# A change to a kernel

A Trainium2 kernel in raw Bass. Each change is traced through the code before it is run; then its result is given, and at the end why.

## The inputs

From the reference program:

~~~python
D_MODEL = 1024
BATCH = 1
SEQ = 512
DEPTH = 1
DEC_BATCH = 8
DEC_SEQ = 1
PAST_LEN = 4096
PAGE_SIZE = 128
CHUNK = 128
A_HEADS = 8
A_HEAD_DIM = D_MODEL // A_HEADS
A_WIDTH = A_HEADS * A_HEAD_DIM
B_HEAD_DIM = 64
B_HEADS = D_MODEL // B_HEAD_DIM
B_WIDTH = B_HEADS * B_HEAD_DIM
W_LORA = 64
A_LORA = 64
G_LORA = 128
SHIFT_WIDTH = 3 * B_WIDTH + W_LORA + A_LORA + G_LORA
OFF_U = 0
OFF_V = A_WIDTH
OFF_SHIFT = 2 * A_WIDTH
OFF_GATE_A = OFF_SHIFT + SHIFT_WIDTH
OFF_GATE_B = OFF_GATE_A + D_MODEL
IN_COLS = OFF_GATE_B + D_MODEL
N_GROUPS = 4
EXPERTS_PER_GROUP = 8
N_EXPERTS = N_GROUPS * EXPERTS_PER_GROUP
TOP_K = 2
D_EXPERT = 256
RMS_EPS = 1e-6
LN_EPS = 1e-5
GN_EPS = 64e-5
kernel_name = 'hybrid_sgu_rwkv7_hmoe_step'
~~~

The reference program's inputs, by name, type and shape:

~~~text
x_prompt: float32 [1, 512, 1024]
x_sample: float32 [8, 1, 1024]
state_wkv: float32 [1, 8, 16, 64, 64]
state_shift: float32 [1, 8, 3328]
norm_mix_w: float32 [1, 1024]
w_in: float32 [1, 1024, 7424]
sgu_ln_w: float32 [1, 8, 128]
sgu_ln_b: float32 [1, 8, 128]
sgu_w_s: float32 [1, 8, 128, 128]
sgu_b: float32 [1, 8, 128]
rwkv_mu: float32 [1, 3328]
w_lora_up: float32 [1, 64, 1024]
w_bias: float32 [1, 1024]
a_lora_up: float32 [1, 64, 1024]
a_bias: float32 [1, 1024]
g_lora_up: float32 [1, 128, 1024]
k_k: float32 [1, 1024]
k_a: float32 [1, 1024]
r_k: float32 [1, 16, 64]
lnx_w: float32 [1, 16, 64]
lnx_b: float32 [1, 16, 64]
proj_a: float32 [1, 1024, 1024]
proj_b: float32 [1, 1024, 1024]
w_out: float32 [1, 1024, 1024]
norm_ffn_w: float32 [1, 1024]
router_group: float32 [1, 1024, 4]
router_group_bias: float32 [1, 4]
router_expert: float32 [1, 1024, 32]
router_expert_bias: float32 [1, 32]
moe_w_gate: float32 [1, 32, 1024, 256]
moe_w_up: float32 [1, 32, 1024, 256]
moe_w_down: float32 [1, 32, 256, 1024]
norm_final_w: float32 [1024]
~~~

## The kernel

This version passes the check below. Parts that the changes do not touch are left out, as marked.

~~~python
import math
from collections import namedtuple
from contextlib import ExitStack
import concourse.bass as bass
from concourse import mybir
F32 = mybir.dt.float32
I32 = mybir.dt.int32
ALU = mybir.AluOpType
ACT = mybir.ActivationFunctionType
AX = mybir.AxisListType
P = 128
D = 1024
NK = D // P
TP = 512
TS = 8
T = TP + TS
TH = T // 2
NT = TP // P
HD = 64
NP = D // P
CH = 64
# ... lines 22 to 26 left out
OFF_SHIFT = 2 * D
SHIFT = 3 * D + 256
NSH = SHIFT // P
OFF_GA = OFF_SHIFT + SHIFT
OFF_GB = OFF_GA + D
NE = 32
# ... lines 33 to 35 left out
CAP = P // 2
# ... lines 37 to 49 left out
RKV = (1, 0, 2)
# ... lines 51 to 54 left out
    def __init__(self, eng, sem, base=0):
        self.eng, self.sem, self.n, self.base = eng, sem, 0, base
# ... lines 57 to 70 left out
        step.did(eng.scalar_tensor_tensor(out=t, in0=t, scalar=-0.5, in1=x, op0=ALU.mult, op1=ALU.mult))
        step.wait()
        step.did(eng.scalar_tensor_tensor(out=y, in0=t, scalar=1.5, in1=y, op0=ALU.add, op1=ALU.mult))
# ... lines 74 to 79 left out
    start, rows = VEC[name]
# ... lines 81 to 83 left out
    def sem(name):
        sems.append(nc.alloc_semaphore(name))
        return sems[-1]
# ... lines 87 to 95 left out
        step.did(eng.affine_select(out=view, in_=view, compare_op=op, fill=fill, base=base,
                                   pattern=pattern, channel_multiplier=cm))
# ... lines 98 to 111 left out
        rows = m.causal[HD * half:HD * (half + 1), :]
# ... lines 113 to 132 left out
    step.did(eng.scalar_tensor_tensor(out=out, in0=diff[:, :], scalar=mu, in1=cols[:, 1:T + 1],
                                      op0=ALU.mult, op1=ALU.add))
    step.wait()
def first_rows(eng, m, pair, own, sem):
    other = slice(HD, P) if own.start == 0 else slice(0, HD)
    which = own.start // HD
    first = m.cum[own, pair, 0:CH]
# ... lines 140 to 175 left out
    def do(ins):
        step.did(ins)
        step.wait()
# ... lines 179 to 187 left out
def product(eng, bank, w, x, first=True, last=True):
    for k in range(NK // 2):
        ins = eng.matmul(bank[:, 0:TH], w[:, k, :], x[:, k, :], start=(first and k == 0), stop=(last and k == NK // 2 - 1),
                         skip_group_check=True)
# ... lines 192 to 208 left out
def phase_inputs(nc, m, a):
    ctx, sb, ps, sem = open_phase(nc)
    with ctx:
# ... lines 212 to 214 left out
        before = [sb(f"rk_before{e}", [P, T]) for e in range(2)]
# ... lines 216 to 222 left out
        ms = sb("x_ms", [P, NT + 1])
# ... lines 224 to 227 left out
        rows = m.k_flat[:, 0:P]
# ... lines 229 to 309 left out
        def _(eng):
# ... lines 311 to 319 left out
            def load(s):
                first = OFF_SHIFT + RKV[s % 3] * D + s // 3 * 2 * P
# ... lines 322 to 340 left out
        def _(eng):
            def turn_x(at, j):
# ... lines 343 to 347 left out
                for h in range(2):
                    if at >= 2:
                        eng.wait_ge(s_xe, 2 * (at - 2) + h + 1)
                    for k in range(4):
                        kk = 4 * h + k
# ... lines 353 to 447 left out
        def _(eng):
# ... lines 449 to 465 left out
            def turned(s):
                eng.wait_ge(s_prod, 7 * s + 1)
                if s >= 2:
                    eng.wait_ge(s_mixed, 2 * (s - 2) + 2)
                eng.activation(cols[s % 2][0][:, late], bank_x[:, 0:TH], ACT.Copy).then_inc(s_t1, 1)
            for n in range(2):
                eng.wait_ge(s_lp, n + 1)
                eng.activation(split(xcols[:, n, 1:T + 1]), halves(psl[n]), ACT.Copy).then_inc(s_le, 1)
# ... lines 474 to 476 left out
                if n == 0:
                    eng.activation(m.lora_in[0:HD, :], xs[0:HD, 0, :], ACT.Tanh).then_inc(s_lora, 1)
                    eng.activation(m.lora_in[HD:P, :], xs[HD:P, 0, :], ACT.Copy).then_inc(s_lora, 1)
# ... lines 480 to 492 left out
            def kept_sums(p):
                eng.wait_ge(s_bo, p + 1)
                eng.activation(split(ta[p % 2][:, :]), halves(psz), ACT.Copy).then_inc(s_bo_read, 1)
# ... lines 496 to 521 left out
            def shifted(s, e):
                c = at_row(s % 3, s // 3 * 2 + e)
                mu, src = vec(m, "rwkv_mu")[:, c:c + 1], cols[s % 2][e]
# ... lines 525 to 531 left out
                eng.activation(before[e][:, 1:TP], src[:, 1:TP], ACT.Copy, scale=mu).then_inc(s_before, 1)
            def first_block(s):
                eng.wait_ge(s_prod, 7 * s + 3)
                eng.activation(cols[s % 2][0][:, early], bank_x[:, 0:TH], ACT.Copy).then_inc(s_xf, 1)
# ... lines 536 to 571 left out
        def _(eng):
            def root(first, last):
                at = slice(first, last)
                eng.wait_ge(s_sq, last)
                eng.tensor_scalar(ms[:, at], ms[:, at], 1.0 / D, RMS_EPS, ALU.mult, ALU.add).then_inc(s_ms, 1)
                eng.wait_ge(s_ms, 2 if first else 1)
                rsqrt(eng, Steps(eng, s_rstd, RSQRT_STEPS if first else 0), rstd[:, at], ms[:, at], half[:, at])
            def columns(at, j):
                n = P if j < NT else TS
                for h in range(2):
                    eng.wait_ge(s_xt, 2 * at + h + 1)
                    w = vec(m, "norm_mix_w")[:, 4 * h:4 * h + 4].unsqueeze(2).to_broadcast([P, 4, n])
                    src = psx[2 * (at % 2) + h][:, 0:4 * n].rearrange("p (k t) -> p k t", t=n)
                    eng.tensor_tensor(m.xT[:, 4 * h:4 * h + 4, j * P:j * P + n], src, w, ALU.mult).then_inc(s_xe, 1)
            eng.memset(ms[:, :], 1.0).then_inc(s_zero, 1)
# ... lines 587 to 764 left out
def load_uv(eng, m, a, slot, h):
    for n, off in enumerate((OFF_V, 0)):
        eng.dma_start(m.w_uv[:, slot, n], w_cols(a["w_in"], slice(h * P + off, h * P + off + P))).then_inc(m.s_uv[slot], 16)
def phase_chunks(nc, m, a):
    ctx, sb, ps, sem = open_phase(nc)
    with ctx:
# ... lines 771 to 792 left out
        s_mb, s_lk, s_nb, s_bkt, s_v_e, s_x1, s_z1, s_w_e, s_x_e, s_z_e, s_rh_e, s_u_e, s_y_e, s_st, s_s0 = \
            (pair_sems(n) for n in ("mb", "lk", "nb", "bkt", "v_e", "x1", "z1", "w_e", "x_e", "z_e", "rh_e", "u_e",
# ... lines 795 to 801 left out
        def b64(ap, at=0):
# ... lines 803 to 824 left out
        def _(eng):
# ... lines 826 to 840 left out
            def turn_x(c, g):
                eng.wait_ge(s_x1[g], c + 1)
                eng.wait_ge(s_mb[g], c + 1)
# ... lines 844 to 923 left out
            def new_y(c, g):
                mb = mbs[c % 2]
# ... lines 926 to 972 left out
        def _(eng):
# ... lines 974 to 981 left out
            for n, t in ((0, m.r), (2, m.k), (3, m.v), (4, m.kk), (5, m.br)):
                eng.activation(V[:, n, :].rearrange("p (b n) -> p b n", b=TS), t[:, :, TP:T].rearrange("p n b -> p b n"),
                               ACT.Copy).then_inc(s_lw, 1)
# ... lines 985 to 990 left out
            for c in range(NC):
                for g in range(G):
                    eng.wait_ge(s_zt[g], c + 1)
                    eng.activation(Z[:, grp(g), :], b64(bank[g][0]), ACT.Copy).then_inc(s_z1[g], 1)
                for g in range(G):
                    if c:
                        eng.wait_ge(s_st[g], c)
                        eng.wait_ge(s_y[g], c)
                        eng.activation(wv[lo, grp(g), 0, :], st[lo, grp(g), :], ACT.Copy).then_inc(s_s0[g], 1)
                for g in range(G):
                    eng.wait_ge(s_tk[g], c + 1)
                    eng.activation(bkt[:, grp(g), :], b4(bank[g][2]), ACT.Copy).then_inc(s_bkt[g], 1)
                eng.wait_ge(s_tb[1], c + 1)
                eng.activation(wv[hi, grp(1), 0, :], b64(bank[1][3])[hi], ACT.Copy).then_inc(s_v_e[1], 1)
                eng.activation(wv[lo, grp(1), 1, :], b64(bank[1][3])[lo], ACT.Copy).then_inc(s_v_e[1], 1)
                for lv in range(NL):
                    if lv < NL - 1:
                        for g in range(G):
                            eng.wait_ge(s_z[g], c * (NL - 1) + lv + 1)
                            eng.activation(Z[:, grp(g), :], b64(bank[g][2]), ACT.Copy).then_inc(s_z_e[g], 1)
                    if lv == 2:
                        for g in range(G):
                            eng.wait_ge(s_rhs[g], c + 1)
                            eng.activation(rh[:, grp(g), :], b64(bank[g][0]), ACT.Copy).then_inc(s_rh_e[g], 1)
                    for g in range(G):
                        eng.wait_ge(s_x[g], c * NL + lv + 1)
                        eng.activation(X[:, grp(g), :], b64(bank[g][3]), ACT.Copy).then_inc(s_x_e[g], 1)
                    if lv == 0 and c + 1 < NC:
                        exponentials(c + 1)
                    if lv == 3:
                        for g in range(G):
                            eng.wait_ge(s_ry[g], c + 1)
                            eng.activation(m.r[:, grp(g), tokens(c)], b64(bank[g][0], GP * HD), ACT.Copy).then_inc(s_rh_e[g], 1)
                for g in range(G):
                    eng.wait_ge(s_u[g], c + 1)
                    eng.activation(wv[lo, grp(g), 0, :], b64(bank[g][2])[lo], ACT.Copy).then_inc(s_u_e[g], 1)
            for g in range(G):
                eng.wait_ge(s_fin, g + 1)
                eng.activation(sto[:, grp(g), :], b4(bank[g][2])[0:HD], ACT.Copy).then_inc(s_sto, 1)
        @block.vector
        def _(eng):
            step = Steps(eng, s_step)
            def masked_n(c, g):
                eng.wait_ge(s_eo[g], c + 1)
                eng.tensor_tensor(mbs[c % 2][:, grp(g), :], b4(bank[g][0]),
                                  m.causal[:, :].unsqueeze(1).to_broadcast([P, GP, P]), ALU.mult).then_inc(s_mb[g], 1)
# ... lines 1037 to 1043 left out
            def new_state(c, g):
# ... lines 1045 to 1049 left out
                eng.tensor_tensor(st[:, grp(g), :], st[:, grp(g), :],
                                  running(c, CH, CH + 1)[:, grp(g), :].to_broadcast([P, GP, HD]), ALU.mult).then_inc(s_st[g], 1)
# ... lines 1052 to 1096 left out
        def _(eng):
            def with_diagonal(c, g):
                eng.wait_ge(s_mb[g], c + 1)
                eng.tensor_tensor(nb[:, grp(g), :], mbs[c % 2][:, grp(g), 0:CH],
                                  m.ident2[:, :].unsqueeze(1).to_broadcast([P, GP, CH]), ALU.add).then_inc(s_nb[g], 1)
# ... lines 1102 to 1104 left out
                eng.tensor_tensor(X[:, grp(g), :], nb[:, grp(g), :],
                                  m.levels[:, 0, :].unsqueeze(1).to_broadcast([P, GP, CH]), ALU.mult).then_inc(s_x1[g], 1)
# ... lines 1107 to 1155 left out
def phase_gating(nc, m, a):
    ctx, sb, ps, sem = open_phase(nc)
    with ctx:
# ... lines 1159 to 1197 left out
        def _(eng):
            for t, src in ((lnw, a["sgu_ln_w"]), (lnb, a["sgu_ln_b"])):
                eng.dma_start(t[:, :], row(src)).then_inc(s_row, 16)
# ... lines 1201 to 1219 left out
        def _(eng):
            def turn_v(h):
# ... lines 1222 to 1227 left out
                eng.transpose(psx[0:TS, 0:P], gv[:, h % 2, TP:T], m.ident[:, :]).then_inc(s_t, 1)
# ... lines 1229 to 1235 left out
            for h in range(NP + 1):
# ... lines 1237 to 1251 left out
                product(eng, bank_x, w.b21, x.a12, first=False).then_inc(m.s_hp, 1)
# ... lines 1253 to 1255 left out
                product(eng, bank_y, w.t3, x.s3, first=False, last=False).then_inc(m.s_hp, 1)
# ... lines 1257 to 1261 left out
                product(eng, bank_y, w.t4, x.a22, first=False).then_inc(m.s_hp, 1)
                eng.wait_ge(s_sum, sums + 3)
                product(eng, bank_w, w.b22, x.s4, first=False).then_inc(m.s_hp, 1)
# ... lines 1265 to 1290 left out
        def _(eng):
# ... lines 1292 to 1297 left out
            for h in range(NP + 1):
                func = ACT.Gelu_apprx_tanh if h < NP else ACT.Sigmoid
                eng.wait_ge(m.s_hp, 7 * h + 1)
                if 2 <= h < NP:
                    eng.wait_ge(s_t, h - 1)
                eng.activation(tile_a(h)[:, late], bank_x[:, 0:TH], ACT.Copy).then_inc(s_t1, 1)
# ... lines 1304 to 1312 left out
        def _(eng):
            step = Steps(eng, s_step)
            def do(ins):
                step.did(ins)
                step.wait()
# ... lines 1318 to 1337 left out
            def turned(c):
                return pst[:, c * P:(c + 1) * P] if c < NT else psx[0:TS, 0:P]
            def rows(c):
                return P if c < NT else TS
            def moments(h):
                eng.wait_ge(s_t, h + 1)
# ... lines 1344 to 1427 left out
def load_set(eng, m, a, i):
    kind, pair = GATES_AHEAD[i]
    stage_b, proj = pair >= NP // 2, kind == "branch"
    src = (a["proj_b"] if stage_b else a["proj_a"]) if proj else a["w_in"]
    first = (0 if proj else OFF_GB if stage_b else OFF_GA) + pair % (NP // 2) * 2 * P
    eng.dma_start(m.w_set[:, i % SETS], w_cols(src, slice(first, first + 2 * P))).then_inc(m.s_set[i % SETS], 16)
def phase_merge(nc, m, a):
    ctx, sb, ps, sem = open_phase(nc)
    with ctx:
# ... lines 1437 to 1449 left out
        turned, means, squares = psq[:, 0:HD], psq[:, HD:2 * HD], psq[:, 2 * HD:3 * HD]
        by_pair = lambda ap: ap.rearrange("p (n b) -> p n b", b=TS)
        (s_t1, s_sum, s_xg, s_xp, s_g, s_mul, s_mg, s_ws, s_m, s_yc, s_sq, s_v, s_var, s_l, s_og, s_ogs, s_ln, s_rs,
         s_yb, s_step, s_rows) = \
            (sem("m_" + n) for n in ("t1", "sum", "xg", "xp", "g", "mul", "mg", "ws", "m", "yc", "sq", "v", "var", "l",
                                     "og", "ogs", "ln", "rs", "yb", "step", "rows"))
        (s_yst, s_ysr, s_ms, s_ycs, s_sqs, s_vs, s_vars, s_lns, s_rss, s_ybs, s_cv, s_state) = \
            (sem("m_" + n) for n in ("yst", "ysr", "ms", "ycs", "sqs", "vs", "vars", "lns", "rss", "ybs", "cv", "state"))
# ... lines 1458 to 1501 left out
        def _(eng):
# ... lines 1503 to 1531 left out
            for i in range(1, n_sets):
# ... lines 1533 to 1557 left out
                product(eng, bank_x, w.b21, x.a12, first=False).then_inc(m.s_prod, 1)
# ... lines 1559 to 1563 left out
                product(eng, bank_y, w.t3, x.s3, first=False, last=False).then_inc(m.s_prod, 1)
# ... lines 1565 to 1574 left out
                product(eng, bank_y, w.t4, x.a22, first=False).then_inc(m.s_prod, 1)
# ... lines 1576 to 1580 left out
                product(eng, bank_w, w.b22, x.s4, first=False).then_inc(m.s_prod, 1)
# ... lines 1582 to 1589 left out
        def _(eng):
# ... lines 1591 to 1601 left out
            for i in range(1, n_sets):
# ... lines 1603 to 1610 left out
                eng.activation(dst[:, 0, late], bank_x[:, 0:TH], ACT.Copy).then_inc(s_t1, 1)
# ... lines 1612 to 1618 left out
                if p < NP:
# ... lines 1620 to 1622 left out
                    eng.activation(split(og[:, p % 3, :]), halves(psl), ACT.Copy).then_inc(s_og, 1)
                    eng.wait_ge(s_og, p + 1)
                    eng.activation(ogs[:, p, :], og[:, p % 3, TP:T], ACT.Copy).then_inc(s_ogs, 1)
# ... lines 1626 to 1640 left out
            def do(ins):
                step.did(ins)
                step.wait()
# ... lines 1644 to 1814 left out
    for n, src in enumerate((a["moe_w_gate"], a["moe_w_up"])):
# ... lines 1816 to 1822 left out
def phase_tail(nc, m, a):
    ctx, sb, ps, sem = open_phase(nc)
    NTT = NT + 1
    NL = NG + NE
    with ctx:
# ... lines 1828 to 1832 left out
        xn = sb("tl_xn", [P, NTT, D])
        ms = sb("tl_ms", [P, NTT])
# ... lines 1835 to 1847 left out
        member = sb("ro_member", [P, NTT, NE])
        rk = sb("ro_rk", [P, 2, NTT])
        gx = sb("ro_gx", [P, NTT, NG])
        need = sb("ro_need", [P, NE], I32)
# ... lines 1852 to 1861 left out
        xidx = sb("ex_xidx", [P, EXTRA + 1], I32)
        sidx = sb("ex_sidx", [P, NE + EXTRA], I32)
        gidx_now = sb("ex_gidx_now", [P, 1], I32)
# ... lines 1865 to 1870 stand in the diff
        psT = ps("tl_psT", [P, 2, 512])
        psC = ps("tl_psC", [P, 2, 512])
        psr, psl = psC[:, 0, :], psC[:, 1, :]
        pso = (psA, psB)
        psg = (psA[:, 0, :], psA[:, 1, :])
        psd = (psB[:, 0, :], psB[:, 1, :])
        psh = psr
        ranks_of = psl[:, 0:(NTT + 1) * NE].rearrange("p (t e) -> p t e", e=NE)
        totals = psl[:, NTT * NE:(NTT + 1) * NE]
        lists, lists_rs = psl[:, 256:256 + NE], psl[:, 256 + NE:256 + 2 * NE]
        lists_x, lists_x_rs = psl[:, 320:320 + EXTRA], psl[:, 320 + EXTRA:320 + 2 * EXTRA]
# ... lines 1882 to 1896 stand in the diff
        at_list_x = to_x.rearrange("p (c t q) -> p c t q", c=2, q=2 * EXTRA)
        as_slot = lambda flat: flat.rearrange("p (n k f) -> p n k f", n=2, f=DE)
# ... lines 1899 to 1906 left out
        square_out = {0: xn[:, 1, :], NT: xn[:, 1, :], 1: xn[:, 2, :], 2: xn[:, 3, :], 3: xnT_all[:, 0:D]}
        s_x = [sem(f"o_in{j}") for j in range(NTT)]
        s_tok = [sem(f"o_tok{j}") for j in range(NTT)]
        s_keep = [sem(f"o_keep{j}") for j in range(NTT)]
# ... lines 1911 to 1919 stand in the diff
            (sem("e_" + n) for n in ("list", "list_x", "t", "xgT", "gu", "sg", "h", "ht", "hte", "d", "yo", "now", "gate",
                                     "gu_free", "d_free"))
# ... lines 1922 to 1924 left out
        size = [P] * NT + [TS]
        order = (0, NT, 1, 2, 3)
        at = {j: i for i, j in enumerate(order)}
        nth_of = {j: i + 1 for i, j in enumerate(order)}
        groups = ((0, NT), (1, 2), (3,))
        halves_of = (slice(0, CAP), slice(CAP, P))
# ... lines 1931 to 1934 left out
        def passes(eng):
            eng.wait_ge(s_passes, 1)
            return eng.value_load(m.passes[0:1, 0:1], min_val=1, max_val=EXTRA)
        @code.sync
        def _(eng):
# ... lines 1940 to 1949 left out
            eng.wait_ge(s_xn, nth_of[1])
# ... lines 1951 to 1961 left out
            eng.wait_ge(s_xn, NTT)
# ... lines 1963 to 1996 left out
        def _(eng):
            eng.iota(pr[:, :], [[-1, NE]], base=NE, channel_multiplier=0, allow_small_or_imprecise_dtypes=True).then_inc(s_io, 1)
            eng.iota(nth[:, :], [[1, EXTRA]], base=0, channel_multiplier=0, allow_small_or_imprecise_dtypes=True).then_inc(s_io, 1)
            eng.iota(slots, [[1, CAP]], base=0, channel_multiplier=0, allow_small_or_imprecise_dtypes=True).then_inc(s_io, 1)
            for j, i in at.items():
                eng.iota(val[:, :, i], [[PITCH, 2]], base=j * P - EMPTY, channel_multiplier=1,
                         allow_small_or_imprecise_dtypes=True).then_inc(s_io, 1)
            eng.memset(xidx[:, :], EMPTY).then_inc(s_io, 1)
            for t in (oh, rk, top, logits, member, pg):
                eng.memset(t[tuple([slice(None)] * len(t.shape))], 0.0).then_inc(s_io, 1)
            def gather(p):
                eng.indirect_dma_start(out=xg[:, p % 2, :], out_offset=None, in_=m.d_tok,
                                       in_offset=bass.IndirectOffsetOnAxis(ap=gidx[:, p:p + 1], axis=0),
                                       bounds_check=T - 1, oob_is_err=False).then_inc(s_in[p % 2], 16)
# ... lines 2011 to 2015 left out
                eng.wait_ge(s_yo, k + 1)
                scatter(k % 2, sidx[:, k:k + 1])
# ... lines 2018 to 2026 stand in the diff
                eng.wait_ge(s_t, p + 1)
                if p + 2 <= NE // 2:
                    if p + 2 == NE // 2:
                        eng.wait_ge(s_list_x, 1)
                    gather(p + 2)
# ... lines 2032 to 2035 left out
            n = passes(eng)
            with eng.Fori(0, n) as q:
                eng.wait_ge(s_now, q * 2 + 1)
                eng.sem_inc(s_gate, 1)
                eng.indirect_dma_start(out=xg[0:CAP, 0, :], out_offset=None, in_=m.d_tok,
                                       in_offset=bass.IndirectOffsetOnAxis(ap=gidx_now[0:CAP, 0:1], axis=0),
                                       bounds_check=T - 1, oob_is_err=False).then_inc(s_in[0], 16)
                eng.wait_ge(s_now, q * 2 + 2)
# ... lines 2044 to 2050 stand in the diff
                w = w_parts[part]
                for h in range(2):
                    for k in range(NK // 2):
                        last = eng.matmul(pso[j % 2][:, h, :], m.mg[:, part * NK // 2 + k, j * P:(j + 1) * P],
                                          w[:, k, h * 512:(h + 1) * 512],
                                          start=(part == 0 and k == 0), stop=(part == 1 and k == NK // 2 - 1),
                                          skip_group_check=(j == 0))
                last.then_inc((s_lo, s_o)[part], 1)
            def out_sample():
                for part, w in enumerate(w_parts):
                    for k in range(NK // 2):
                        for q in range(4):
                            last = eng.matmul(psl[32 * q:32 * q + TS, 0:256], m.mg[:, part * NK // 2 + k, TP:T],
                                              w[:, k, q * 256:(q + 1) * 256], start=(part == 0 and k == 0),
                                              stop=(part == 1 and k == NK // 2 - 1), tile_position=(0, 32 * q),
                                              skip_group_check=True)
# ... lines 2067 to 2084 left out
            def scores(j):
# ... lines 2086 to 2090 left out
                for k in range(NK):
                    last = eng.matmul(psr[0:size[j], j * NL:(j + 1) * NL], xnT[:, j % 2, k, :] if j < NT else xnTs[:, k, :],
                                      m.rt[:, k, :], start=(k == 0), stop=(k == NK - 1))
                return last
            def rank_tile(j):
                n, i = size[j], at[j]
                return eng.matmul(ranks_of[:, i, :], m.below[0:n, :], member[0:n, i, :], start=(i == 0), stop=False,
                                  skip_group_check=True)
            def count_tile(j):
                n, i = size[j], at[j]
# ... lines 2101 to 2106 stand in the diff
                    for rows in halves_of:
                        last = eng.matmul(psl[rows, 256:256 + 2 * NE], at_slot[0:n, at[j], c, :], at_list[0:n, at[j], c, :],
                                          start=False, stop=False, skip_group_check=True)
# ... lines 2110 to 2129 left out
            eng.wait_ge(s_mb, 1)
            rank_tile(0)
            count_tile(0)
            rank_tile(NT).then_inc(s_rank, 1)
            scores(2).then_inc(s_r, 1)
            out_part(3, 1)
            eng.wait_ge(s_slot, 1)
            count_tile(NT)
            list_tile(0)
            list_tile(NT)
# ... lines 2140 to 2151 stand in the diff
            last.then_inc(s_listed, 1)
            eng.wait_ge(s_list, 2)
            count_tile(3).then_inc(s_tot, 1)
            def turn(at):
                for kk in range(NK):
                    last = eng.transpose(psT[:, kk // 4, (kk % 4) * P:(kk % 4 + 1) * P], xg[:, at, kk * P:(kk + 1) * P],
                                         m.ident[:, :])
                last.then_inc(s_t, 1)
            def gate_up(x, at, slots_of, out):
                w = m.wgu[x].rearrange("p n k (h f) -> p k n h f", h=2)
                for kk in range(NK):
                    for h, rows in enumerate(halves_of):
                        last = eng.matmul(psg[out][rows, 0:DE].rearrange("s (n f) -> s n f", n=2),
                                          xgT[:, at, kk, slots_of], w[:, kk, :, h, :], start=(kk == 0), stop=(kk == NK - 1))
# ... lines 2166 to 2168 left out
            def down(x, out):
                for kk in range(DE // P):
                    for h, rows in enumerate(halves_of):
                        last = eng.matmul(psd[out][rows, :], hT[:, out, kk, :], m.wd[x][:, kk, h * 512:(h + 1) * 512],
# ... lines 2173 to 2180 stand in the diff
                eng.wait_ge(s_hte, k + 1)
                eng.wait_ge(m.s_down[k % DOWNS], 16 * (k // DOWNS + 1))
                if k >= 2:
                    eng.wait_ge(s_yo, k - 1)
# ... lines 2185 to 2198 stand in the diff
                eng.wait_ge(s_h, k + 1)
                if k:
                    eng.wait_ge(s_hte, k)
                turn_h(k % 2)
                if k == 4:
                    eng.wait_ge(s_over, 1)
                    for j in range(NTT):
                        for c in range(2):
                            for rows in halves_of:
                                last = eng.matmul(psl[rows, 320:320 + 2 * EXTRA], at_slot_x[0:size[j], c, at[j], :],
                                                  at_list_x[0:size[j], c, at[j], :],
                                                  start=False, stop=False, skip_group_check=True)
                    last.then_inc(s_listed_x, 1)
            down_block(NE - 1)
            n = passes(eng)
            with eng.Fori(0, n) as q:
                eng.wait_ge(s_xgT, q * 2 + (NE + 2))
# ... lines 2216 to 2219 left out
                eng.wait_ge(s_hte, q + NE)
                turn_h(0)
                eng.wait_ge(s_hte, q + (NE + 1))
# ... lines 2223 to 2229 stand in the diff
                    eng.matmul(ps2[:, h, :], m.ident[:, :], fx[:, j, h * 512:(h + 1) * 512], start=True, stop=False,
                               skip_group_check=True)
            def combined(ps2, j):
                eng.wait_ge(s_fy[j], 16)
                for c in range(2):
                    for h in range(2):
                        last = eng.matmul(ps2[:, h, :], diag[:, j // 2, c, :], fy[j // 2][:, j % 2, c, h * 512:(h + 1) * 512],
                                          start=False, stop=(c == 1), skip_group_check=True)
# ... lines 2238 to 2240 left out
            kept(psA, 0)
            eng.wait_ge(s_xgT, n * 2 + (NE + 2))
            kept(psT, 2)
# ... lines 2244 to 2246 left out
        def _(eng):
            def square(j):
# ... lines 2249 to 2252 left out
                eng.activation(square_out[j][0:n, :], x2(j), ACT.Square, accum_out=ms[0:n, i - 1:i]).then_inc(s_sq, 1)
            def store(j):
                n, i = size[j], nth_of[j]
                eng.wait_ge(s_xn, i)
                eng.dma_start(m.d_tok[j * P:j * P + n, :], xn[0:n, j, :]).then_inc(s_tok[j], 16)
                eng.dma_start(m.d_x2[j * P:j * P + n, :], x2(j)).then_inc(s_keep[j], 16)
            def evacuate(j, half, s_from, s_to):
# ... lines 2260 to 2262 left out
                eng.activation(xnT[:, j % 2, 4 * half:4 * half + 4, :], psT[:, half, :].rearrange("p (k t) -> p k t", t=P),
                               ACT.Copy).then_inc(s_to, 1)
# ... lines 2265 to 2277 left out
            evacuate(2, 1, s_t2, s_te2)
            eng.wait_ge(s_r, 2)
            square(3)
# ... lines 2281 to 2305 stand in the diff
                hidden(k % 2)
            n = passes(eng)
            with eng.Fori(0, n) as q:
# ... lines 2309 to 2314 left out
                eng.wait_ge(s_t, q + (NE // 2 + 2))
                rows(0)
            def square_final(i, src, r):
                eng.activation(junk[0:r, i % 2, :], src, ACT.Square, accum_out=fms[0:r, i:i + 1]).then_inc(s_fsq, 1)
# ... lines 2319 to 2334 left out
        def _(eng):
            step = Steps(eng, s_step)
            def do(ins):
                step.did(ins)
                step.wait()
            eng.memset(fms[:, :], 1.0)
            eng.memset(ms[:, :], 1.0).then_inc(s_zero, 1)
# ... lines 2342 to 2361 left out
            def weighted(j):
                n = size[j]
                eng.wait_ge(s_x2, nth_of[j])
                eng.tensor_tensor(xn[0:n, j, :].rearrange("s (k p) -> s p k", p=P), x2(j).rearrange("s (p k) -> s p k", k=NK),
                                  gf[0:n, :].rearrange("s (p k) -> s p k", k=NK), ALU.mult).then_inc(s_xn, 1)
            def choose(group):
                first, count = at[group[0]], len(group)
                here = slice(first, first + count)
# ... lines 2370 to 2376 left out
                eng.wait_ge(s_lg, first + count)
                w32, b4, b32, most = trial[:, 0:count, :], q4[:, 0:count, :], marks[:, 0:count, :], mx[:, 0:count]
                def pick(src, best, order_of, scratch, width, out, op):
                    full = [P, count, width]
                    do(eng.tensor_reduce(best, src, AX.X, ALU.max))
                    if count == 1:
                        do(eng.scalar_tensor_tensor(out=scratch[:, 0, :], in0=src[:, 0, :], scalar=best, in1=order_of,
                                                    op0=ALU.is_ge, op1=ALU.mult))
                    else:
                        do(eng.tensor_tensor(scratch, src, best.unsqueeze(2).to_broadcast(full), ALU.is_ge))
                        do(eng.tensor_tensor(scratch, scratch, order_of.unsqueeze(1).to_broadcast(full), ALU.mult))
                    do(eng.tensor_reduce(most, scratch, AX.X, ALU.max))
                    do(eng.tensor_tensor(out, scratch, most.unsqueeze(2).to_broadcast(full), op))
# ... lines 2390 to 2399 left out
                eng.tensor_tensor(member[:, here, :], oh[:, 0, here, :], oh[:, 1, here, :], ALU.add).then_inc(s_mb, 1)
# ... lines 2401 to 2403 left out
                for i in range(first, first + count):
                    step.did(eng.tensor_scalar(at_list[:, i, :, NE:2 * NE], oh[:, :, i, :], rstd[:, i:i + 1], None, ALU.mult))
            def place(first, last):
                count = last - first
                there = slice(first, last)
                for c in range(2):
                    step.did(eng.tensor_tensor(mine[:, 0:count, c, :], oh[:, c, there, :], ranks_of[:, there, :], ALU.mult))
                step.wait()
                do(eng.tensor_reduce(rk[:, :, there].rearrange("p c t -> p t c"), mine[:, 0:count, :, :], AX.X, ALU.add))
                full = [P, 2, CAP]
                for i in range(first, last):
                    last_one = eng.tensor_tensor(at_slot[:, i, :, :], slots.unsqueeze(1).to_broadcast(full),
                                                 rk[:, :, i].unsqueeze(2).to_broadcast(full), ALU.is_equal)
                    if i + 1 < last:
# ... lines 2418 to 2423 stand in the diff
            add(0)
            weighted(0)
# ... lines 2426 to 2433 left out
            eng.wait_ge(s_io, 15)
            eng.wait_ge(s_keep[NT], 16)
            eng.wait_ge(s_tok[NT], 16)
# ... lines 2437 to 2441 left out
            eng.wait_ge(s_rank, 1)
            place(0, 2)
            eng.wait_ge(s_r, 2)
            choose(groups[1])
# ... lines 2446 to 2455 stand in the diff
            step.wait()
            eng.tensor_scalar(gidx[:, 0:NE // 2], gidx[:, 0:NE // 2], -1 - PITCH, None, ALU.bitwise_and).then_inc(s_list, 1)
            eng.tensor_tensor(gx[:, :, :], logits[:, :, 0:NG], pg[:, :].unsqueeze(2).to_broadcast([P, NTT, NG]), ALU.subtract)\
               .then_inc(s_d, 1)
            eng.tensor_tensor(top[:, 1, :], top[:, 1, :], top[:, 0, :], ALU.subtract).then_inc(s_e, 1)
            for h, rows in enumerate(halves_of):
                step.did(eng.tensor_scalar(sidx[rows, 0:NE], lists[rows, :], 2.0, float(2 * EMPTY + h), ALU.mult, ALU.add))
            step.did(eng.tensor_copy(slot_rs[:, 0:NE], lists_rs))
            step.wait()
# ... lines 2465 to 2472 stand in the diff
            def result(out):
                eng.tensor_copy(yo[:, out, :], psd[out]).then_inc(s_yo, 1)
# ... lines 2475 to 2481 left out
            def weights():
                eng.wait_ge(s_exp, 2)
# ... lines 2484 to 2487 left out
            def extras():
                shift = CAP.bit_length() - 1
                eng.wait_ge(s_need, 1)
# ... lines 2491 to 2499 left out
                eng.sem_inc(s_passes, 1)
            def overflow_lists():
# ... lines 2502 to 2515 left out
                do(eng.tensor_tensor(at_list_x[:, :, :, 0:EXTRA], flags, val[:, :, :].unsqueeze(3).to_broadcast(lists16), ALU.mult))
                for c in range(2):
                    do(eng.tensor_tensor(flags[:, c], flags[:, c], rstd[:, :].unsqueeze(2).to_broadcast([P, NTT, EXTRA]), ALU.mult))
                slots64 = [P, 2, NTT, CAP]
                do(eng.tensor_tensor(at_slot_x, slots.unsqueeze(1).unsqueeze(1).to_broadcast(slots64),
                                     spot[:, :, :].unsqueeze(3).to_broadcast(slots64), ALU.is_equal))
                eng.sem_inc(s_over, 1)
            def extra_indices():
                eng.wait_ge(s_listed_x, 1)
# ... lines 2525 to 2527 left out
                    step.did(eng.tensor_scalar(sidx[rows, NE:NE + EXTRA], lists_x[rows, :], 2.0, float(2 * EMPTY + h),
                                               ALU.mult, ALU.add))
# ... lines 2530 to 2544 stand in the diff
                    extras()
                if k == 1:
# ... lines 2547 to 2555 left out
            n = passes(eng)
            with eng.Fori(0, n) as q:
                eng.tensor_copy(rs_now[:, :], slot_rs[:, bass.ds(q + NE, 1)])
                eng.tensor_copy(gidx_now[0:CAP, :], xidx[0:CAP, bass.ds(q + 1, 1)]).then_inc(s_now, 1)
# ... lines 2560 to 2562 left out
                eng.wait_ge(s_down, q + (NE + 1))
                eng.wait_ge(s_y[0], q * 16 + NE // 2 * 16)
                eng.tensor_copy(sidx_now[:, :], sidx[:, bass.ds(q + NE, 1)]).then_inc(s_now, 1)
# ... lines 2566 to 2572 stand in the diff
                eng.wait_ge(s_fy[j], 16)
                for c in range(2):
                    y = fy[j // 2][:, j % 2, c, :] if j < NT else fys[0:TS, c, :]
# ... lines 2576 to 2580 left out
            def scaled(i, src, dst, gain):
                n = size[final[i]]
                eng.scalar_tensor_tensor(out=dst, in0=src, scalar=rstd[0:n, i:i + 1], in1=gain, op0=ALU.mult, op1=ALU.mult)\
# ... lines 2584 to 2611 left out
def build(nc, a):
# ... lines 2613 to 2621 left out
    whole, sb = scope()
    with whole:
# ... lines 2624 to 2639 left out
        m.passes = sb("passes", [P, 2], I32)
# ... lines 2641 to 2646 left out
        mixer, sb = scope()
        with mixer:
# ... lines 2649 to 2696 left out
            m.psA = across.enter_context(nc.psum_tensor("tl_psA", [P, 2, 512], F32))
            phase_merge(nc, m, a)
        late, sb = scope()
# ... lines 2700 to 2722 left out
~~~

## The check

Each version is built for the chip and then run in the instruction-level simulator with its race detector on. The run must end, and the outputs must be finite and agree with the reference within bounds. A version can fail by a data race, a semaphore race, a deadlock, NaN or inf, wrong values, a read of memory that it has not written, or a refusal by the build. The simulator fills memory that was never written with NaN and refuses most reads of bytes that still belong to an earlier tile. The race detector takes semaphore waits and drains, with what follows from them, as order. Queue order serves between TensorE's matmuls and transposes, except in the row-tile case below; on another engine it does not order a compute instruction's write after an earlier compute instruction's read, whatever the distance. It also counts as data races, when nothing orders them, two engines on one PSUM bank and 32-partition quadrant, reads included; two matmuls from different row tiles of one tiling mode into one bank and quadrant; and two Pool instructions in which different Q7 cores both read or both write the same 16 partitions, the cores being counted from each operand's start partition. A wait on an engine's compute instruction covers its earlier compute instructions. Most reads of SBUF or PSUM bytes last written under another tensor's name are refused, padding included.

## Change 1, to the kernel above

~~~diff
--- before.py
+++ after.py
@@ -1865,6 +1865,10 @@
         sidx_now = sb("ex_sidx_now", [P, 1], I32)
         sg = sb("ex_sg", [P, 2, P])
         hT = sb("ex_hT", [P, 2, DE // P, CAP])
+        lists_in = sb("ro_lists_in", [P, 4 * NTT * NE])
+        picked = sb("ro_picked", [P, 2, P])
+        want = sb("ro_want", [P, NTT, 2])
+        warm = sb("ex_warm", [P, 1])
         fms = sb("fi_ms", [P, NTT])
         psA = m.psA
         psB = m.psv
@@ -1882,15 +1886,17 @@
         turned_s = psr[:, 320:320 + NK * TS].rearrange("p (k t) -> p k t", t=TS)
         xnT = xnT_all[:, :].rearrange("p (b k t) -> p b k t", b=2, k=NK)
         w_parts = (m.w_out_lo, w_hi[:, :].rearrange("p (k c) -> p k c", c=D))
-        xg = xn[:, 0:2, :]
-        xgT = xn[:, 2:4, :].rearrange("p a (k s) -> p a k s", s=P)
+        xg = xn[:, 2:4, :]
+        xgT = xn[:, 0:2, :].rearrange("p a (k s) -> p a k s", s=P)
         yo = xn[:, 4, :].rearrange("p (x c) -> p x c", x=2)
         slots, trial, marks = (t[:, NK * T - 2 * NE:NK * T] for t in m.wide)
         trial, marks = (t.rearrange("p (t e) -> p t e", e=NE) for t in (trial, marks))
         mine = sg[:, :, :].rearrange("p n s -> p (n s)")[:, 0:6 * NE].rearrange("p (t c e) -> p t c e", c=2, e=NE)
         to_slot, to_x = x2s[:, 0:2 * NTT * CAP], x2s[:, 2 * NTT * CAP:2 * NTT * (CAP + NE)]
         at_slot = to_slot.rearrange("p (t c s) -> p t c s", c=2, s=CAP)
-        at_list = xn[:, 4, 0:4 * NTT * NE].rearrange("p (t c e) -> p t c e", c=2, e=2 * NE)
+        early_picked = hT[:, :, :, :].rearrange("p x k s -> p x (k s)")
+        picks = (early_picked[:, 0, :], early_picked[:, 1, :], picked[:, 0, :], picked[:, 1, :], early_picked[:, 0, :])
+        at_list = lists_in[:, :].rearrange("p (t c e) -> p t c e", c=2, e=2 * NE)
         past = to_slot[:, 0:EXTRA * NE].rearrange("p (q e) -> p q e", e=NE)
         at_slot_x = to_slot.rearrange("p (c t s) -> p c t s", c=2, s=CAP)
         work = to_x.rearrange("p (c t e) -> p c t e", c=2, e=NE)
@@ -1911,9 +1917,9 @@
         (s_w, s_o, s_os, s_lo, s_x2, s_sq, s_ms, s_xn, s_t1, s_t2, s_ts, s_te, s_te2, s_tes, s_r, s_lg, s_rts, s_zero,
          s_step) = (sem("o_" + n) for n in ("w", "o", "os", "lo", "x2", "sq", "ms", "xn", "t1", "t2", "ts", "te", "te2",
                                             "tes", "r", "lg", "rts", "zero", "step"))
-        s_io, s_mb, s_rank, s_slot, s_tot, s_listed, s_need, s_over, s_listed_x, s_d, s_e, s_exp, s_passes = \
-            (sem("g_" + n) for n in ("io", "mb", "rank", "slot", "tot", "listed", "need", "over", "listed_x", "d", "e",
-                                     "exp", "passes"))
+        s_io, s_mb, s_rank, s_pick, s_slot, s_tot, s_listed, s_need, s_over, s_listed_x, s_d, s_e, s_exp, s_passes = \
+            (sem("g_" + n) for n in ("io", "mb", "rank", "pick", "slot", "tot", "listed", "need", "over", "listed_x", "d",
+                                     "e", "exp", "passes"))
         s_in = [sem(f"e_x{n}") for n in range(2)]
         s_y = [sem(f"e_y{n}") for n in range(2)]
         (s_list, s_list_x, s_t, s_xgT, s_gu, s_sg, s_h, s_ht, s_hte, s_down, s_yo, s_now, s_gate, s_gu_free, s_d_free) = \
@@ -2018,9 +2024,8 @@
             for j in range(NTT):
                 eng.wait_ge(s_tok[j], 16)
             eng.wait_ge(s_list, 1)
-            gather(0)
+            eng.wait_ge(s_t, 1)
             gather(1)
-            eng.wait_ge(s_t, 1)
             gather(2)
             eng.wait_ge(s_list, 2)
             for p in range(1, NE // 2 + 1):
@@ -2044,7 +2049,7 @@
                 eng.wait_ge(s_yo, q + (NE + 1))
                 eng.sem_inc(s_gate, 1)
                 scatter(0, sidx_now[:, 0:1])
-            eng.wait_ge(s_in[0], n * 16 + (NE // 4 + 1) * 16)
+            eng.wait_ge(s_in[0], n * 16 + NE // 4 * 16)
         @code.tensor
         def _(eng):
             def out_part(j, part):
@@ -2101,6 +2106,12 @@
                 return eng.matmul(ranks_of[:, i + 1:NTT + 1, :], m.ones[0:n, :],
                                   member[0:n, i, :].unsqueeze(1).to_broadcast([n, NTT - i, NE]), start=False, stop=False,
                                   skip_group_check=True)
+            def first_rows_of(j):
+                n = size[j]
+                for kk in range(NK):
+                    last = eng.matmul(psA[:, kk // 4, (kk % 4) * P:(kk % 4 + 1) * P], xn[0:n, j, kk * P:(kk + 1) * P],
+                                      picks[at[j]][0:n, :], start=(j == 0), stop=(j == 3), skip_group_check=True)
+                return last
             def list_tile(j):
                 n = size[j]
                 for c in range(2):
@@ -2140,12 +2151,20 @@
             eng.wait_ge(s_mb, 2)
             for j in (1, 2):
                 rank_tile(j)
-                count_tile(j)
+                last = count_tile(j)
+            last.then_inc(s_rank, 1)
             turn_tile(3)
             eng.wait_ge(s_lg, 4)
             scores(3).then_inc(s_r, 1)
+            eng.wait_ge(s_xn, NTT)
+            eng.wait_ge(s_pick, 2)
+            for j in (0, NT, 1):
+                first_rows_of(j)
             eng.wait_ge(s_mb, 3)
             rank_tile(3).then_inc(s_rank, 1)
+            first_rows_of(2)
+            eng.wait_ge(s_pick, 3)
+            first_rows_of(3).then_inc(s_t, 1)
             eng.wait_ge(s_slot, 2)
             for j in (1, 2, 3):
                 last = list_tile(j)
@@ -2173,8 +2192,8 @@
                                           start=(kk == 0), stop=(kk == DE // P - 1))
                 last.then_inc(s_down, 1)
             def turn_pair(p):
-                eng.wait_ge(s_in[p % 2], 16 * (p // 2 + 1))
-                if p:
+                eng.wait_ge(s_in[p % 2], 16 * (p // 2 + p % 2))
+                if p > 1:
                     eng.wait_ge(s_xgT, 2 * p)
                 turn(p % 2)
             def down_block(k):
@@ -2185,14 +2204,13 @@
                 down(k % DOWNS, k % 2)
             eng.wait_ge(s_te, NT)
             eng.wait_ge(s_te2, NT)
-            turn_pair(0)
             for k in range(NE):
                 eng.wait_ge(s_xgT, 2 * (k // 2) + 2)
                 eng.wait_ge(m.s_gate_up[k % SLOTS], 32 * (k // SLOTS + 1))
                 if k >= 2:
                     eng.wait_ge(s_h, k - 1)
                 gate_up(k % SLOTS, k // 2 % 2, halves_of[k % 2], k % 2)
-                if k % 2 == 0:
+                if k % 2:
                     turn_pair(k // 2 + 1)
                 if k:
                     down_block(k - 1)
@@ -2223,7 +2241,7 @@
                 eng.wait_ge(m.s_down[SPARE_D], q * 16 + (NE // DOWNS + 1) * 16)
                 eng.wait_ge(s_yo, q + NE)
                 down(SPARE_D, 0)
-                eng.wait_ge(s_in[0], q * 16 + (NE // 4 + 2) * 16)
+                eng.wait_ge(s_in[0], q * 16 + (NE // 4 + 1) * 16)
                 turn(0)
             def kept(ps2, j):
                 for h in range(2):
@@ -2281,25 +2299,27 @@
             evacuate(3, 0, s_t1, s_te)
             evacuate(3, 1, s_t2, s_te2)
             store(3)
+            def rows(at, src=psT):
+                eng.activation(xgT[:, at, 0:4, :], src[:, 0, :].rearrange("p (k s) -> p k s", s=P), ACT.Copy).then_inc(s_xgT, 1)
+            eng.wait_ge(s_t, 1)
+            eng.wait_ge(s_tok[0], 16)
+            rows(0, psA)
             eng.wait_ge(s_d, 1)
             eng.activation(gx[:, :, :], gx[:, :, :], ACT.Exp).then_inc(s_exp, 1)
             eng.wait_ge(s_e, 1)
             eng.activation(top[:, 1, :], top[:, 1, :], ACT.Exp).then_inc(s_exp, 1)
-            def rows(at):
-                eng.activation(xgT[:, at, 0:4, :], psT[:, 0, :].rearrange("p (k s) -> p k s", s=P), ACT.Copy).then_inc(s_xgT, 1)
+            eng.activation(warm[:, :], ms[:, 0:1], ACT.Silu)
             def silu(out, scale):
                 eng.activation(sg[:, out, :], psg[out][:, 0:P], ACT.Silu, scale=scale).then_inc(s_sg, 1)
             def hidden(out):
                 eng.activation(hT[:, out, :, :], psh[:, 0:P].rearrange("p (k s) -> p k s", s=CAP), ACT.Copy).then_inc(s_hte, 1)
-            eng.wait_ge(s_t, 1)
-            rows(0)
             eng.wait_ge(s_list, 2)
             for k in range(NE):
                 eng.wait_ge(s_gu, k + 1)
                 silu(k % 2, slot_rs[:, k:k + 1])
                 if k == 26:
                     eng.sem_inc(s_gu_free, 1)
-                if k % 2 == 0:
+                if k % 2:
                     eng.wait_ge(s_t, k // 2 + 2)
                     rows((k // 2 + 1) % 2)
                 eng.wait_ge(s_ht, k + 1)
@@ -2418,6 +2438,19 @@
                         step.did(last_one)
                 step.wait()
                 last_one.then_inc(s_slot, 1)
+            def pick(first, last):
+                here = slice(first, last)
+                do(eng.scalar_tensor_tensor(out=want[:, here, :], in0=ranks_of[:, here, 0:2], scalar=1.0, in1=member[:, here, 0:2],
+                                            op0=ALU.add, op1=ALU.mult))
+                for i in range(first, last, 2):
+                    count = min(2, last - i)
+                    full = [P, 2 * count, CAP]
+                    out = (picked if i == 2 else early_picked)[:, 0:count, :].rearrange("p i (e s) -> p (i e) s", e=2)
+                    ranks = want[:, i:i + count, :].rearrange("p i e -> p (i e)").unsqueeze(2).to_broadcast(full)
+                    eng.scalar_tensor_tensor(out=out, in0=slots.unsqueeze(1).to_broadcast(full), scalar=1.0, in1=ranks,
+                                             op0=ALU.add, op1=ALU.is_equal).then_inc(s_pick, 1)
+            def turned(at, src=psT):
+                eng.tensor_copy(xgT[:, at, 4:8, :], src[:, 1, :].rearrange("p (k s) -> p k s", s=P)).then_inc(s_xgT, 1)
             eng.wait_ge(m.s_rt, 80)
             eng.tensor_tensor(m.rt[:, :, :], m.rt[:, :, :], vec(m, "norm_ffn_w").unsqueeze(2).to_broadcast([P, NK, NL]),
                               ALU.mult).then_inc(s_rts, 1)
@@ -2446,10 +2479,16 @@
             add(3)
             weighted(3)
             stats(4, NTT)
+            eng.wait_ge(s_rank, 2)
+            pick(0, 4)
             eng.wait_ge(s_r, 3)
             choose(groups[2])
-            eng.wait_ge(s_rank, 2)
+            eng.wait_ge(s_rank, 3)
+            pick(4, NTT)
             place(2, NTT)
+            eng.wait_ge(s_t, 1)
+            eng.wait_ge(s_tok[0], 16)
+            turned(0, psA)
             eng.wait_ge(s_listed, 1)
             for h, rows in enumerate(halves_of):
                 step.did(eng.tensor_scalar(gidx[rows, 0:NE // 2], lists[rows, h::2], float(EMPTY), None, ALU.add))
@@ -2465,8 +2504,6 @@
             eng.sem_inc(s_list, 1)
             eng.wait_ge(s_tot, 1)
             eng.tensor_scalar(need[:, :], totals, float(CAP - 1), None, ALU.add).then_inc(s_need, 1)
-            def rows(at):
-                eng.tensor_copy(xgT[:, at, 4:8, :], psT[:, 1, :].rearrange("p (k s) -> p k s", s=P)).then_inc(s_xgT, 1)
             def product(out, scale):
                 eng.scalar_tensor_tensor(out=sg[:, out, :], in0=psg[out][:, P:2 * P], scalar=scale, in1=sg[:, out, :],
                                          op0=ALU.mult, op1=ALU.mult).then_inc(s_h, 1)
@@ -2530,15 +2567,13 @@
                 step.wait()
                 do(eng.tensor_scalar(xidx[:, 0:EXTRA], xidx[:, 0:EXTRA], -1 - PITCH, None, ALU.bitwise_and))
                 eng.tensor_copy(gidx[:, NE // 2:NE // 2 + 1], xidx[:, 0:1]).then_inc(s_list_x, 1)
-            eng.wait_ge(s_t, 1)
-            rows(0)
             weights()
             for k in range(NE):
                 eng.wait_ge(s_sg, k + 1)
                 product(k % 2, slot_rs[:, k:k + 1])
-                if k % 2 == 0:
+                if k % 2:
                     eng.wait_ge(s_t, k // 2 + 2)
-                    rows((k // 2 + 1) % 2)
+                    turned((k // 2 + 1) % 2)
                 if k:
                     result_block(k - 1)
                 if k == 0:
@@ -2566,7 +2601,7 @@
                 result(0)
                 eng.sem_inc(s_d_free, 1)
                 eng.wait_ge(s_t, q + (NE // 2 + 2))
-                rows(0)
+                turned(0)
             def sum_up(j):
                 n = size[j]
                 dst = fx[:, j, :] if j < NT else fxs
~~~

### Trace

1. The diff in order.
   - New SBUF tensors `lists_in`, `picked`, `want`, `warm`.
   - `xg` moves to `xn[:, 2:4]` and `xgT` to `xn[:, 0:2]`. `picks` is built over `hT` and `picked`, and `at_list` moves to `lists_in`.
   - New semaphore `s_pick`.
   - Pool: `gather(0)` is removed, and `wait_ge(s_t, 1)` now comes before `gather(1)`. The final `s_in[0]` count drops by 16.
   - PE: `first_rows_of` writes `psA`. `s_rank` gains an increment after `count_tile(2)`. `turn_pair` counts change, and the turn moves to odd k.
   - ACT: `rows(0, psA)`, `warm`, odd k.
   - DVE: `pick`, `turned`, `s_rank` 3, odd k.

2. New SBUF views. `order` is (0, 4, 1, 2, 3), so `at` is 0→0, 4→1, 1→2, 2→3, 3→4. `hT` is [P, 2, 2, 64], so `early_picked` is [P, 2, 128]. Tiles 0, 4, 1, 2, 3 therefore use early 0, early 1, picked 0, picked 1, early 0. `pick(0, 4)` runs i = 0 and 2 with count 2, giving `s_pick` 2. `pick(4, 5)` gives 3. PE waits for 2 and then 3, which matches.

3. Does `pick(4, NTT)` overwrite early 0 while tile 0's matmuls read it? DVE waits for `s_rank` 3, carried by `rank_tile(3)`, which PE issues after `first_rows_of(0)`. Matmuls complete in program order, so the read is over. ACT's later `hidden` writes `hT` only after `s_ht`, which is later than every `first_rows_of`.

4. Is `pick` reading `ranks_of` in `psl` against a PE write? After the second `s_rank` increment PE goes to `turn_tile(3)`, then `scores(3)` into `psr` (the other bank), then `psA`. The next printed write to `psl` is `rank_tile(3)`, behind `wait_ge(s_pick, 2)`. The `want` read is finished by `do(...)` before those increments. At that moment ranks for i = 0..3 are complete: the counts of 0, 4 and 1 have been added before i = 3 is used. Rows above 8 of tile 4 have `member` zero from the memset, and the matmul takes only `[0:n]`.

5. Deadlock between PE and DVE? PE gives `s_rank` 2 before waiting for `s_xn` 5 or `s_pick` 2. DVE passes `weighted(3)` and `stats(4, NTT)` and then needs `s_rank` 2 for `pick(0, 4)`. DVE then waits for `s_r` 3, incremented by `scores(3)` ahead of PE's pick wait. `choose(groups[2])` gives `s_mb` 3, PE gives `s_rank` 3, and DVE gives `s_pick` 3. The chain runs through.

6. Is `psA` free when `first_rows_of` begins? Earlier contents are `out_part(0)` and `out_part(2)`. Their readers precede `weighted(3)` through `s_x2`, whose wait is printed; the `add` body is left out. Afterwards ACT reads bank 0 and DVE bank 1, both after `s_t` 1. `gate_up(0)` into `psA` waits for `s_xgT` 2, so both reads are over.

7. Values left by `first_rows_of`. The loop is `for kk in range(NK)`, output `psA[:, kk // 4, (kk % 4) * P:...]`, `start=(j == 0)`. Four 128-column regions share one 2 KiB bank, and each is an accumulation over tiles 0, 4, 1, 2, 3. Does each region keep tile 0's part?
   - j = 0, kk = 0: start clears the bits of bank 0 on all four quadrants, writes columns 0–127 and sets their bits.
   - j = 0, kk = 1: start again clears the whole bank's bits, columns 0–127 included, and sets 128–255.
   - j = 0, kk = 2 and 3 likewise. After kk = 3 only columns 384–511 have bits set. Bank 1 ends the same way, with only kk = 7 set.
   - j = 4, kk = 0: no start and the bit is clear, so the matmul overwrites columns 0–127. Tile 0's sum is lost. The same happens for kk = 1, 2, 4, 5, 6; kk = 3 and 7 add as meant.
   - j = 1, 2, 3: bits are now set everywhere, so these add correctly.

   The Trainium skill's PSUM page states this: two groups open in one bank and quadrant cannot both use `first_mm`, for the second clears the first's bits and the next matmul overwrites, with no error raised. `skip_group_check=True` turns off the group check, so no refusal is evident.

8. Size of the effect. Every slot of experts 0 and 1 filled by a token of tile 0 (the first 128 tokens) receives zero for six of the eight 128-feature blocks: tile 4's selection has no match in those slots, so the overwrite puts zeros there. About a quarter of those experts' rows enter `gate_up(0)` and `gate_up(1)` with three quarters of their features missing. Everything stays finite. With top-2 routing over 32 experts, about eight tokens for each of the two experts would be wrong.

9. Remaining semaphores. `gather(2)` is now the first increment of `s_in[0]`; `turn_pair(2)` waits for 16*(1+0) = 16. `turn_pair(1)` waits for 16 on `s_in[1]`, and `turn_pair(3)` for 32. `turn_pair(16)` at k = 31 waits for 128, and gathers 2..16 even give eight. The pass loop's 144 + 16q and the end's 128 + 16n agree. `s_t` is 1 from the picks plus 16 pairs = 17, and the loop asks for q + 18 for its own turns.

10. Memory reuse of `xn`. `rows(0, psA)` and `turned(0, psA)` write `xn[:, 0]` after `s_tok[0]` and `s_t` 1, so both the store and the PE read are over. `gather(1)` fills `xn[:, 3]` and `gather(2)` `xn[:, 2]`, after all `s_tok` and `s_t` 1. `xgT[:, 1]` in `xn[:, 1]` is written only after `s_t` 2, which follows `gather(1)` and so every store. `yo` in `xn[:, 4]` is written after the first down product. At k = 3, `xgT[:, 0]` is refilled after `s_t` 3, which PE raises after `gate_up` of k = 1.

11. Operands. `pick` reads one PSUM tensor (`ranks_of`) beside SBUF `member`. The later ops are SBUF only, in the same start quadrant. `warm` reads `ms[:, 0:1]`, memset and long complete. The tensors add about 6.7 KB per partition; the total cannot be formed from what is printed.

12. Weighing. Orders and counts close in the printed lines. The repeated start in step 7 occurs on every schedule, needs no timing, and leaves finite but wrong inputs for experts 0 and 1. The forecast is wrong values at the comparison with the reference.

Verdict before the run: it gives wrong values (chance of passing: 5 in 100).

### Result

The version passed the check.

## Why change 1 passed

A near version failed with a data race:

~~~text
RaceCondition: Single-core race (core 0)
WRITE(tl_xn) without proper synchronization with prior op READ(tl_xn) that updates o_tok2 to 16, but this WRITE only waited on o_tok2 >= 0 since its last clear or decrement (115 increments before that are not counted). The prior op is SDMA packets on HWDGE queue of Activation (qActDynamicHW) engines 0,1,2,3,4,5,6,7,8,9,10,11,12,13,14,15 (#12 on engine 0).
[cut]
~~~

From that version to this one:

~~~diff
--- before.py
+++ after.py
@@ -1887,6 +1887,6 @@
         xnT = xnT_all[:, :].rearrange("p (b k t) -> p b k t", b=2, k=NK)
         w_parts = (m.w_out_lo, w_hi[:, :].rearrange("p (k c) -> p k c", c=D))
-        xg = xn[:, 0:2, :]
-        xgT = xn[:, 2:4, :].rearrange("p a (k s) -> p a k s", s=P)
+        xg = xn[:, 2:4, :]
+        xgT = xn[:, 0:2, :].rearrange("p a (k s) -> p a k s", s=P)
         yo = xn[:, 4, :].rearrange("p (x c) -> p x c", x=2)
         slots, trial, marks = (t[:, NK * T - 2 * NE:NK * T] for t in m.wide)
@@ -2303,4 +2303,5 @@
                 eng.activation(xgT[:, at, 0:4, :], src[:, 0, :].rearrange("p (k s) -> p k s", s=P), ACT.Copy).then_inc(s_xgT, 1)
             eng.wait_ge(s_t, 1)
+            eng.wait_ge(s_tok[0], 16)
             rows(0, psA)
             eng.wait_ge(s_d, 1)
@@ -2487,4 +2488,5 @@
             place(2, NTT)
             eng.wait_ge(s_t, 1)
+            eng.wait_ge(s_tok[0], 16)
             turned(0, psA)
             eng.wait_ge(s_listed, 1)
~~~

The easiest place to break is the first write of `xgT[:, 0]`. `rows(0, psA)` and `turned(0, psA)` wait for no gather, so the `s_tok` waits on Pool do not protect them. In the near version `xgT` was `xn[:, 2:4]`, so both wrote `xn[:, 2, :]`, which `store(2)` may still be sending to `m.d_tok`. The message matches: a write to `tl_xn` against a read by the Activation queue's DMA, with `o_tok2` not waited for. The writer is likely one of those two.

This version puts `xgT` on `xn[:, 0:2]` and adds `eng.wait_ge(s_tok[0], 16)` on ACT and DVE. That closes the store of tile 0. `s_t` 1 closes PE's own reads of `xn`. The rule comes from the message: a compute engine's write over bytes that a DMA reads must be ordered after that DMA's read, by waits or drains and what follows from them. `xgT[:, 1]` is written after `s_t` 2, hence after `gather(1)` and Pool's wait on every `s_tok[j]`.

The pass shows values within bounds. It does not show whether the simulator kept tile 0's partial sums in `psA` or lost them within the bounds.

The trace in hindsight. Step 7 carried the forecast, and step 8 its size. It quoted `start=(j == 0)` and took for granted that the check would fail by the PSUM page's rule: `first_mm` clears the bits of the whole bank in the written quadrants. The recount under that rule stands: six of eight blocks would lose tile 0. The run reported no failure, so the page's rule and the result do not agree on a visible error. The run does not separate a narrower clear in the simulator from a loss inside the bounds. The trace knew neither the simulator's clear nor the bounds, yet the verdict left a pass only 5 in 100; that was too low. On a chip the page still predicts the loss; not run.

Step 10 closed the decisive race correctly. It did not set the swap of `xg` and `xgT` beside the two added `s_tok[0]` waits as a deliberate pair, although both were in the diff. The counts of step 9 hold. Two smaller statements are wrong. Step 11's 6.7 KB should be about 3.6 KB per partition: 2560 bytes for `lists_in`, 1024 for `picked`, 40 for `want` and 4 for `warm`. Step 4's zero rows of `member` above 8 do not follow from the memset, since `choose` writes `member[:, here, :]` on all partitions; only the slice `[0:n]` keeps those rows out.

To carry over. When a change writes a buffer earlier than the gathers that used to come first, check that the new writer itself is ordered, by waits or drains and what follows from them, after the outgoing DMA of exactly that slice. Several `start=True` regions in one PSUM bank and quadrant, continued later, remain a chip risk by the PSUM page even where the simulator passes.
